# A change to a kernel

A Trainium2 kernel in Tile. Each change is traced through the code before it is run; then its result is given, and at the end why.

## The inputs

From the reference program:

~~~python
D_MODEL = 1024
BATCH = 1
SEQ = 1024
DEPTH = 1
DEC_BATCH = 8
DEC_SEQ = 8
PAST_LEN = 8192
PAGE_SIZE = 128
D_FF = 2816
POOL_WINDOWS = (2, 4, 8, 16)
N_POOL_GROUPS = 4
POOL_WIDTH = D_MODEL
POOL_GROUP = POOL_WIDTH // N_POOL_GROUPS
POOL_HIST = 16 - 1
SSD_EXPAND = 2
D_INNER = SSD_EXPAND * D_MODEL
SSD_HEAD_DIM = 64
N_SSD_HEADS = D_INNER // SSD_HEAD_DIM
N_SSD_GROUPS = 4
HEADS_PER_GROUP = N_SSD_HEADS // N_SSD_GROUPS
D_STATE = 128
CONV_WIDTH = 4
BC_DIM = N_SSD_GROUPS * D_STATE
CONV_DIM = D_INNER + 2 * BC_DIM
CHUNK = 128
N_BRANCHES = 2
IN_PROJ_DIM = POOL_WIDTH + D_INNER + CONV_DIM + N_SSD_HEADS + N_BRANCHES * D_MODEL
EPS = 1e-6
kernel_name = 'hybrid_pool_ssd_macaron_step'
~~~

The reference program's inputs, by name, type and shape:

~~~text
x_prompt: float32 [1, 1024, 1024]
x_sample: float32 [8, 8, 1024]
state_pool: float32 [1, 8, 15, 1024]
state_conv: float32 [1, 8, 3, 3072]
state_ssm: float32 [1, 8, 32, 64, 128]
norm_ffn1: float32 [1, 1024]
ffn1_w_in: float32 [1, 1024, 5632]
ffn1_w_out: float32 [1, 2816, 1024]
norm_mix: float32 [1, 1024]
w_in: float32 [1, 1024, 8224]
pool_w_group: float32 [1, 4, 256, 256]
pool_scale: float32 [1, 1024]
pool_w_out: float32 [1, 1024, 1024]
conv_w: float32 [1, 4, 3072]
conv_b: float32 [1, 3072]
dt_bias: float32 [1, 32]
a_log: float32 [1, 32]
d_skip: float32 [1, 32]
ssd_norm: float32 [1, 2048]
ssd_w_out: float32 [1, 2048, 1024]
w_o: float32 [1, 1024, 1024]
norm_ffn2: float32 [1, 1024]
ffn2_w_in: float32 [1, 1024, 5632]
ffn2_w_out: float32 [1, 2816, 1024]
norm_final: float32 [1024]
~~~

## The kernel

This version passes the check below. Parts that the changes do not touch are left out, as marked.

~~~python
from contextlib import ExitStack
import concourse.bass as bass
import concourse.tile as tile
from concourse import mybir
from concourse.masks import make_identity
from concourse._compat import with_exitstack
F32 = mybir.dt.float32
F32R = mybir.dt.float32r
I32 = mybir.dt.int32
AF = mybir.ActivationFunctionType
ALU = mybir.AluOpType
P = 128
D = 1024
KD = D // P
FF = 2816
NFF = FF // P
SEQ = 1024
NB, NT = 8, 8
NS = NB * NT
EPS = 1e-6
HIST = 15
CH = 128
NH, NG, HPG, HD, DS = 32, 4, 8, 64, 128
CONVD = 3072
OFF_U, OFF_Z, OFF_X, OFF_B, OFF_C = 0, 1024, 3072, 5120, 5632
OFF_DT, OFF_G0, OFF_G1 = 6144, 6176, 7200
HALVES = (0, 1)
NTOK = (512, 576)
PIECES = (((0, 512),), ((0, 288), (288, 576)), ((0, 256),), ((256, 576),))
HALF_OF = (0, 1, 1, 1)
NPAIR = (256, 288)
N_ACT, N_PAIR, N_BIG, N_PD = 42, 8, 3, 4
N_RAW, N_W = 6, 3
N_FX, N_S, N_PDF = 17, 4, 6
N_PLAIN, N_APART = (3, 2), 1
N_GATE = (6, 4)
PRODUCTS = (("1", 0), ("2", 1), ("6", 0), ("5", 2), ("7", 0), ("3", 2), ("4", 0))
N_FP = 4
STEP = (5.0, 3.8)
STEP_S = 1.0
POST, RIPE = 1.0, 3.0
GP = (1.5, 1.2)
HN_AT, HN_PACE, HN_R = 3.0, 3.0, 2.0
MP = 2.0
R_WAIT0 = 3.5
R_WAIT = 0.5
F_Y = 0.5
X1_AT = 4.0
T_AT, T_PACE = 2.0, 1.5
TURN_AT, CONST_AT = 60.0, 40.0
HP, HP_ST, HP_EV, HP_SC = 40, 0, 60, 80
SETS = (((0,), (1,), (2,), (3,)), ((0, 1), (2,), (3,)))
PART_AT, PART_W, PART_PACE = 20.0, 6.0, 3.0
NKK, NQ, NA = NFF // 2, 272, 32
# ... lines 55 to 60 left out
IN_PAIRS = "457"
RES2 = {2: (0, (4, 5, 6, 7)), 3: (0, (0, 1, 2, 3)), 4: (1, (0, 1, 2, 3)), 5: (1, (4, 5, 6, 7))}
X_AT, X_PACE, X_LAG, X_LAG_END = 2.0, 1.6, 6, 4
RES_PACE = 3.0
SUM_PACE = 1.5
# ... lines 66 to 75 left out
):
    nc = tc.nc
    V, S, T, G = nc.vector, nc.scalar, nc.tensor, nc.gpsimd
    dma = nc.sync.dma_start
    cp = ctx.enter_context(tc.tile_pool(name="const", bufs=1))
    sp = ctx.enter_context(tc.tile_pool(name="work", bufs=2))
    dp = ctx.enter_context(tc.tile_pool(name="dram", bufs=1, space=bass.MemoryType.DRAM))
    uid = [0]
    def nm(s):
        uid[0] += 1
        return f"{s}_{uid[0]}"
    def act(shape=(P, 576), dt=F32, name="a"):
        return sp.tile(list(shape), dt, tag="act", bufs=N_ACT, name=nm(name))
    def pair(n, name="hl"):
        t = sp.tile([P, 2, 576], F32R, tag="pair", bufs=N_PAIR, name=nm(name))
        return t[:, 0, :n], t[:, 1, :n], t
    stage = {}
    def open_stage(name, npd):
        st = ExitStack()
        stage["p"] = st.enter_context(tc.tile_pool(name=name, bufs=2))
        stage["ps"] = st.enter_context(tc.tile_pool(name=name + "_psum", bufs=8, space=bass.MemoryType.PSUM))
        stage["npd"], stage["name"] = npd, name
        return st
    def big(dt=F32, name="b"):
        return stage["p"].tile([P, 4, 576], dt, tag="big", bufs=N_BIG, name=nm(name))
    def small(shape, name="s", bufs=2, dt=F32, pool=None):
        return (pool or stage["p"]).tile(list(shape), dt, tag=name, bufs=bufs, name=nm(name))
    def fx(dt=F32, name="x"):
        if stage["name"] == "mix":
            return act((P, 576), dt, name)
        return stage["p"].tile([P, 592], dt, tag="fx", bufs=N_FX, name=nm(name))
    def psum(tag="ps", name="ps"):
        npd = stage["npd"]
        return stage["ps"].tile([P, 512], F32, tag=tag, bufs=npd if tag == "pd" else 8 - npd, name=nm(name))
    pe = [0.0]
    chains = []
    class Chain:
        def __init__(self, gen, delay):
            self.gen, self.due, self.done = gen, pe[0] + delay, False
        def step(self):
            try:
                self.due = pe[0] + (next(self.gen) or 0.0)
            except StopIteration:
                self.done = True
                chains.remove(self)
    def start(gen, delay=0.0):
        c = Chain(gen, delay)
        chains.append(c)
        return c
    def later(delay, fn):
        def g():
            fn()
            return
            yield
        return start(g(), delay)
    def hold_back(d):
        for c in chains:
            c.due += d
    def finish(c):
        while not c.done:
            c.step()
    def tick():
        while chains:
            c = min(chains, key=lambda q: q.due)
            if c.due > pe[0]:
                return
            c.step()
    def mm(out, lhsT, rhs, start=True, stop=True, free=False):
        T.matmul(out, lhsT, rhs, start=start, stop=stop, skip_group_check=free)
        pe[0] += max(out.free_size(), 64) / 2400.0 * (1 if rhs.dtype == F32R else 4)
    def tr(out, in_, idn):
        T.transpose(out, in_, idn)
        pe[0] += 0.107
    def const(shape, src, name):
        t = cp.tile(list(shape), F32, tag=name, name=name)
        nc.scalar.dma_start(t, src)
        return t
    ident = cp.tile([P, P], F32, tag="ident", name="ident")
    make_identity(nc, ident)
    ones = cp.tile([P, P], F32, tag="ones", name="ones")
    G.memset(ones, 1.0)
    mhalf = cp.tile([P, 8], F32, tag="mhalf", name="mhalf")
    G.memset(mhalf, -0.5)
    rows = []
    def row_vec(src1d, n):
        rows.append((src1d, n))
        return sum(r[1] for r in rows[:-1])
    i_g1 = row_vec(norm_ffn1[0], KD)
    nr0 = KD
    i_gm = row_vec(norm_mix[0], KD)
    i_g2 = row_vec(norm_ffn2[0], KD)
    i_ps = row_vec(pool_scale[0], KD)
    i_sn = row_vec(ssd_norm[0], 16)
    i_cb = row_vec(conv_b[0], 24)
    i_cw = [row_vec(conv_w[0, j], 24) for j in range(2)]
    nr1 = sum(r[1] for r in rows)
    i_cw += [row_vec(conv_w[0, j], 24) for j in range(2, 4)]
    nr = sum(r[1] for r in rows)
    cols = cp.tile([P, nr], F32, tag="cols", name="cols")
    def load_cols(lo_, hi_):
        rt = act((P, P), name="rows")
        at = 0
        for src, n in rows:
            if lo_ <= at < hi_:
                (dma if lo_ else nc.scalar.dma_start)(rt[at - lo_ : at - lo_ + n, :], src.rearrange("(k p) -> k p", p=P))
            at += n
        yield 8
        pt = psum("ps", "prow")
        tr(pt[:, : hi_ - lo_], rt[: hi_ - lo_, :], ident[: hi_ - lo_, : hi_ - lo_])
        V.tensor_copy(cols[:, lo_:hi_], pt[:, : hi_ - lo_])
    tri = cp.tile([P, P], F32, tag="tri", name="tri")
    strict = cp.tile([P, P], F32, tag="strict", name="strict")
    tri_s = cp.tile([NS, NS], F32, tag="tri_s", name="tri_s")
    strict_s = cp.tile([NS, NS], F32, tag="strict_s", name="strict_s")
    bsel = cp.tile([NS, NB], F32, tag="bsel", name="bsel")
    bsel3 = cp.tile([96, 4], F32, tag="bsel3", name="bsel3")
    invcnt = cp.tile([P, 16], F32, tag="invcnt", name="invcnt")
    dtb = cp.tile([NH, 1], F32, tag="dtb", name="dtb")
    Abc = cp.tile([P, NH], F32, tag="Abc", name="Abc")
    Dcol = cp.tile([P, 16], F32, tag="Dcol", name="Dcol")
    hp = [0]
    late = []
    def load_consts():
        yield from load_cols(nr0, nr1)
        yield from load_cols(nr1, nr)
        for t, src in ((tri, c_tri), (strict, c_strict), (tri_s, c_tri_s), (strict_s, c_strict_s), (bsel, c_bsel),
                       (invcnt, c_invcnt.partition_broadcast(P)), (dtb, dt_bias[0].rearrange("(h o) -> h o", o=1)),
                       (Abc, a_log[0].partition_broadcast(P))):
            hold(t, late[1][:1, 0, :1])
            dma(t, src)
        dsk = d_skip[0].rearrange("(q h) -> h q", h=2)
        for hh in range(2):
            hold(Dcol[hh * HD :], late[1][hh * HD : hh * HD + 1, 0, :1])
            dma(Dcol[hh * HD : (hh + 1) * HD, :], dsk[hh].partition_broadcast(HD))
        for i in range(3):
            hold(bsel3[i * 32 :], late[1][i * 32 : i * 32 + 1, 0, :1])
            dma(bsel3[i * 32 : (i + 1) * 32, :], c_bsel[0:32, 0:4])
        yield 12
        S.activation(Abc, Abc, AF.Exp)
        V.tensor_scalar_mul(Abc, Abc, -1.0)
    xspill = [[dp.tile([P, NTOK[h]], F32, tag=f"xs{h}_{m}", name=f"xspill{h}_{m}") for m in range(KD)] for h in HALVES]
    accd = [[dp.tile([P, NTOK[h]], F32, tag=f"ac{h}_{m}", name=f"accd{h}_{m}") for m in range(KD)] for h in HALVES]
    acs_d = [dp.tile([4, NH, CH], F32, tag=f"acsd{h}", name=f"acsd{h}") for h in HALVES]
    eac_d = [dp.tile([4, NH, CH], F32, tag=f"eacd{h}", name=f"eacd{h}") for h in HALVES]
    acs_sd = dp.tile([NH, NS], F32, tag="acssd", name="acssd")
    cd_sd = dp.tile([NH, NB], F32, tag="cdsd", name="cdsd")
    dtd_sd = dp.tile([NS, NH], F32, tag="dtdsd", name="dtdsd")
    def spill(name, n):
        return [[dp.tile([P, NTOK[h]], F32, tag=f"{name}{h}_{k}", name=f"{name}{h}_{k}") for k in range(n)] for h in HALVES]
    convd, zd, gd, dhd, dld = (spill(*a) for a in (("cv", 24), ("zd", 16), ("gd", 16), ("dh", KD), ("dl", KD)))
    xnd = [dp.tile([P, NTOK[0]], F32, tag=f"xn{k}", name=f"xnd{k}") for k in range(KD)]
    dtp = [dp.tile([P, 576], F32, tag=f"dtp{h}", name=f"dtp{h}") for h in HALVES]
    ahead = {}
    def hold(t, src):
        G.tensor_copy(t[:1, :1], src)
    def load_w(w, k0, nk, c0, ncol=P, behind=None, keep=False, pin=lambda i: i):
        if (k0, c0) in ahead:
            return ahead.pop((k0, c0))
        if (w.tensor.name, k0, c0) in parted:
            nth[0] += 1
            out = []
            for t, src in zip(("wh", "wl"), parted[w.tensor.name, k0, c0]):
                if nth[0] % 2:
                    o = sp.tile([P, 4 * P], F32, tag="wraw", bufs=N_RAW, name=nm(t)).bitcast(F32R)
                else:
                    o = sp.tile([P, 4 * P], F32R, tag=t, bufs=N_W, name=nm(t))
                o = o[:, : nk * P]
                dma(o.bitcast(F32), src)
                out.append(o.rearrange("p (k c) -> p k c", c=ncol))
            return tuple(out)
        raw, wh, wl = (sp.tile([P, 4 * P], d, tag=t, bufs=n, name=nm(t))[:, : nk * ncol]
                       for t, d, n in (("wraw", F32, N_RAW), ("wh", F32R, N_W), ("wl", F32R, N_W)))
        if behind is not None:
            hold(raw, behind)
        dma(raw.rearrange("p (k c) -> p k c", c=ncol),
            w[k0 * P : (k0 + nk) * P, c0 : c0 + ncol].rearrange("(k p) c -> p k c", p=P))
        with tc.high_priority(hp[0]):
            pin(S.activation(wh, raw, AF.Copy))
            pin(V.tensor_tensor(wl, raw, wh.bitcast(F32), op=ALU.subtract))
        if keep:
            to = [dp.tile([P, nk * P], F32, tag=nm("part"), name=nm("part")) for _ in range(2)]
            for a, b in zip(to, (wh, wl)):
                dma(a, b.bitcast(F32))
            parted[w.tensor.name, k0, c0] = to
        return wh.rearrange("p (k c) -> p k c", c=ncol), wl.rearrange("p (k c) -> p k c", c=ncol)
    parted, nth = {}, [0]
    def part(w, chunks, wait=PART_W, pace=PART_PACE):
        for k0, nk, c0 in chunks:
            t = fx(name="pr")[:, : nk * P]
            dma(t.rearrange("p (k c) -> p k c", c=P),
                w[k0 * P : (k0 + nk) * P, c0 : c0 + P].rearrange("(k p) c -> p k c", p=P))
            yield wait
            a = fx(F32R, "ph")[:, : nk * P]
            split(t, a, t.bitcast(F32R))
            yield 2.0
            to = [dp.tile([P, nk * P], F32, tag=nm("part"), name=nm("part")) for _ in range(2)]
            dma(to[0], a.bitcast(F32))
            dma(to[1], t)
            parted[w.tensor.name, k0, c0] = to
            yield max(pace - 2.0, 0.5)
    def products(out, Wh, Wl, kk, cs, xs, k, nk):
        for ps_, (W, lo_) in enumerate(((Wh, False), (Wh, True), (Wl, False))):
            for (h, fh, fl), pts in zip(xs, out):
                X = (fl if lo_ else fh)[k]
                for pt, (a, b) in zip(pts, PIECES[h]):
                    mm(pt[:, : b - a], W[:, kk, cs], X[:, a:b],
                       start=(k == 0 and ps_ == 0), stop=(k == nk - 1 and ps_ == 2))
    def banks(xs, tag, name):
        return [[psum(tag, name) for _ in PIECES[x[0]]] for x in xs]
    def dense(w, rk0, nk, c0, xs, tag="pd", name="pd", keep=False):
        out = banks(xs, tag, name)
        for kb in range(0, nk, 4):
            n4 = min(4, nk - kb)
            wh, wl = load_w(w, rk0 + kb, n4, c0, keep=keep and xs[0][0] == 0)
            for kk in range(n4):
                products(out, wh, wl, kk, slice(0, P), xs, kb + kk, nk)
                tick()
        return out
    def dense2(w, rk0, c0, xs, tags=("pd", "pd"), name="pd"):
        wh, wl = load_w(w, rk0, 2, c0, 2 * P)
        for j in range(2):
            out = banks(xs, tags[j], name)
            for k in range(2):
                products(out, wh, wl, k, slice(j * P, (j + 1) * P), xs, k, 2)
            yield out
            tick()
    def split(src, hi, lo, scale=1.0):
        S.activation(hi, src, AF.Identity, scale=scale)
        if isinstance(scale, float) and scale == 1.0:
            V.tensor_tensor(lo, src, hi.bitcast(F32), op=ALU.subtract)
        else:
            V.scalar_tensor_tensor(lo, src, scale, hi.bitcast(F32), op0=ALU.mult, op1=ALU.subtract)
    def rsqrt(r, ss):
        G.tensor_tensor(r, ss, mhalf[: ss.shape[0], : ss.shape[1]], op=ALU.pow)
    def along(out, r, i, n=P):
        tr(out, r[:n, i : i + 1].broadcast_to([n, P]), ident[:n, :n])
    def rstd(tiles, h, count, out, pace=1.0):
        N = NTOK[h]
# ... lines 314 to 325 left out
        pt = psum("ps", "pss")
# ... lines 327 to 349 left out
    def scaled(out, pts, h, r):
        for pt, (a, b) in zip(pts, PIECES[h]):
            V.tensor_tensor(out[:, a:b], pt[:, : b - a], r[:, a:b], op=ALU.mult)
    def func(out, pts, h, f, scale=1.0):
        for pt, (a, b) in zip(pts, PIECES[h]):
            S.activation(out[:, a:b], pt[:, : b - a], f, scale=scale)
    def wino_weights(w, ka, kb, nk, ca, cb, raws=None):
        if raws is None:
            raws = wino_raw(w, ka, kb, nk, ca, cb)
        a11, a12, a21, a22 = raws
        def add(a, b, op, name):
            t = stage["p"].tile([P, 4 * P], F32, tag="wsum", bufs=N_S, name=nm(name))[:, : nk * P]
            with tc.high_priority(hp[0]):
                G.tensor_tensor(t, a, b, op=op)
            return t
        def parts(a):
            wh, wl = (sp.tile([P, 4 * P], F32R, tag=t, bufs=N_W, name=nm(t))[:, : nk * P] for t in ("wh", "wl"))
            with tc.high_priority(hp[0]):
                S.activation(wh, a, AF.Copy)
                V.tensor_tensor(wl, a, wh.bitcast(F32), op=ALU.subtract)
            return wh.rearrange("p (k c) -> p k c", c=P), wl.rearrange("p (k c) -> p k c", c=P)
# ... lines 371 to 381 left out
    def wino_raw(w, ka, kb, nk, ca, cb):
        out = []
        for k0, c0 in ((ka, ca), (kb, ca), (ka, cb), (kb, cb)):
            raw = sp.tile([P, 4 * P], F32, tag="wraw", bufs=N_RAW, name=nm("wraw"))[:, : nk * P]
            dma(raw.rearrange("p (k c) -> p k c", c=P), w[k0 * P : (k0 + nk) * P, c0 : c0 + P].rearrange("(k p) c -> p k c", p=P))
            out.append(raw)
        return out
    def wino(weights, nk, xs, after, beside=True):
        banks = [[None] * 3 for _ in xs]
        for (p, b), (wh, wl) in zip(PRODUCTS, weights):
# ... lines 392 to 412 left out
    def combine(h, xn, hi, lo, hl, X, pace, gate=None):
# ... lines 414 to 421 left out
        def sub(out, a, b):
            if gate is None:
                G.tensor_tensor(out, a, b, op=ALU.subtract)
                return
            with tc.issue_after(gate):
                G.tensor_tensor(out, a, b, op=ALU.subtract)
        def put(src, p, a=None, b=None):
            both = None
            if a is None:
                t = act((P, 576), F32R, "X")
                a, b = t[:, f], t[:, s_]
                both = t[:, : 2 * n].rearrange("p (a b) -> p a b", a=2)
            S.activation(a, src, AF.Copy)
            V.tensor_tensor(b, src, a.bitcast(F32), op=ALU.subtract)
            X[p].append((a, b) if h else both)
# ... lines 437 to 454 left out
    def ffn_in(wi, ff, xs):
        out = {}
        def after0(p, i, bk):
            A, B, C = bk
# ... lines 459 to 465 left out
            def halves(o, x):
                G.tensor_tensor(o, x[:, f], x[:, s_], op=ALU.add)
# ... lines 468 to 472 left out
            elif p == "6":
                S.copy(v[:, : 2 * n], A)
                if len(xs) == 1:
                    tc.keep_in_program_order(S.activation(g[:, f], g[:, f], AF.Silu))
            elif p == "5":
                S.copy(t[:, : 2 * n], C)
# ... lines 479 to 491 left out
        def after(p, i, bk):
# ... lines 493 to 496 left out
            A, B, C = (b[:, :n] if b is not None else None for b in bk)
# ... lines 498 to 532 left out
        for pt, (a, b) in zip(pu, PIECES[h]):
# ... lines 534 to 537 left out
    def produced(ff, h, g, spilled=False):
        made[ff, h] = None if spilled else g
        kk, odd = divmod(ff, 2)
        if odd:
            if h == 1:
                dma(xq["5"][kk], g[:, NA : NA + 2 * NQ])
        elif h == 0:
            dma(xq["2"][kk][:, :512], g[:, :512])
        else:
            dma(xq["2"][kk][:, 512 : 512 + NA], g[:, :NA])
        if odd and all((2 * kk + i, q) in made for i in range(2) for q in HALVES):
            summing.append(start(sums(kk), SUM_PACE))
# ... lines 550 to 562 left out
        def both(p, out, x0, x1, y, op):
            G.tensor_tensor(out[:, a], x0[:, a], y[:, b0], op=op)
            G.tensor_tensor(out[:, s], x1[:, :NA], y[:, b1], op=op)
            late_.append((xq[p][kk], out[:, :n]))
        def keep():
            while len(late_) > 1:
                dma(*late_.pop(0))
# ... lines 570 to 594 left out
            def first(gen):
                for p in gen:
                    if p is None:
                        return
                    yield p
# ... lines 600 to 605 left out
    def ffn(wi, wo, prep, after, half=None, side=None, gate=None):
        def plain(x):
            for ff in range(N_PLAIN[x[0]]):
                ffn_in_plain(wi, ff, x)
        X = operands(prep, plain, gate)
# ... lines 611 to 622 left out
    def second_weights(wo, p, kp, n2, m0):
        raws = []
        for x, y in BLOCKS2[p]:
            raw = sp.tile([P, 4 * P], F32, tag="wraw", bufs=N_RAW, name=nm("wraw"))[:, : n2 * 2 * P]
# ... lines 627 to 630 left out
        with tc.high_priority(hp[0]):
            if len(raws) > 1:
                s = stage["p"].tile([P, 4 * P], F32, tag="wsum", bufs=N_S, name=nm("ws"))[:, : n2 * 2 * P]
# ... lines 634 to 637 left out
            if len(raws) > 1 or nth[0] % 5 < 3:
                wh, wl = (sp.tile([P, 4 * P], F32R, tag=t, bufs=N_W, name=nm(t))[:, : n2 * 2 * P] for t in ("wh", "wl"))
            else:
                wh, wl = (stage["p"].tile([P, 4 * P], F32R, tag="wsum", bufs=N_S, name=nm(t))[:, : n2 * 2 * P] for t in ("wh", "wl"))
            S.activation(wh, s, AF.Copy)
            V.tensor_tensor(wl, s, wh.bitcast(F32), op=ALU.subtract)
        return [t.rearrange("p (k c) -> p k c", c=2 * P) for t in (wh, wl)]
    def second(wo, after, half):
# ... lines 646 to 649 left out
            def part_x(t, a):
                S.activation(a[:, :n], t[:, :n], AF.Identity)
                V.tensor_tensor(t[:, :n].bitcast(F32R), t[:, :n], a[:, :n].bitcast(F32), op=ALU.subtract)
                X[p].append((a, t.bitcast(F32R)))
# ... lines 654 to 681 left out
        def add(pt, m, side, c, sign):
# ... lines 683 to 689 left out
            for h, at, of, w in to:
# ... lines 691 to 693 left out
                if new:
                    S.activation(o, pt[:, of : of + w], AF.Copy, scale=0.5 * sign)
                    continue
                V.scalar_tensor_tensor(o, pt[:, of : of + w], 0.5 * sign, o, op0=ALU.mult, op1=ALU.add)
        finish(start(fetch_x(ORDER2[0], range(NKK - 1), 0.0)))
        ahead = []
        for at, p in enumerate(ORDER2):
# ... lines 701 to 718 left out
                                xh, xl = X[p][kp + k]
                                for i, (w, x) in enumerate(((0, xh), (0, xl), (1, xh))):
                                    for c in range(2):
                                        mm(pts[j][c][:, :NQ], W[w][:, k, j * P : (j + 1) * P], x[:, c * NQ : (c + 1) * NQ],
                                           start=kp + k == 0 and i == 0, stop=kp + k == NKK - 1 and i == 2)
                                tick()
                    if at == 0 and m0 == 0 and run[0] == 2:
                        while summing:
                            finish(summing.pop())
                        finish(start(fetch_x(p, range(NKK - 1, NKK), 0.0)))
                with tc.high_priority(HP_EV):
                    for j in range(2):
                        for c in range(2):
                            for y, side, sign in INTO2[p]:
                                add(pts[j][c], 4 * y + m0 + j, side, c, sign)
            if at in RES2:
                finish(res)
            if p == "7":
                after(0, [C[m, 0] for m in range(KD)])
            if p == "3" and half:
                half(1, [C[m, 1] for m in range(KD)])
        after(1, [C[m, 1] for m in range(KD)])
    def rest(c, gen):
        finish(c)
        yield from gen
    xq = {p: [dp.tile([P, 2 * NQ], F32, tag=f"xq{p}_{k}", name=f"xq{p}_{k}") for k in range(NKK)] for p in ORDER2}
    hdram = [[dp.tile([P, NTOK[h]], F32, tag=f"hd{h}_{k}", name=f"hd{h}_{k}") for k in range(NFF)] for h in HALVES]
    def blocks_of(h):
        bl = [(x_prompt[0, (4 * h + i) * P : (4 * h + i + 1) * P, :], i * P, P) for i in range(4)]
        if h == 1:
            bl.append((x_sample.rearrange("b t d -> (b t) d"), 512, NS))
        return bl
    def load_x(h, out):
        N = NTOK[h]
        blocks = blocks_of(h)
        nb = len(blocks)
        ss = small((P, 4, 5), "xss", 2)
        if h == 1:
            G.memset(ss, 1.0)
        raws = []
        for src, _, c in blocks:
            raws.append([])
            for q in range(2):
                t = act((P, 512), name="xin")
                if h == 1:
                    hold(t, late[0][:1, 0, :1])
                dma(t[:c, :], src[:, q * 512 : (q + 1) * 512])
                raws[-1].append(t)
        late.append(ss)
        yield X1_AT if h else 0.2
        if h == 0:
            pts = [psum("pd" if k < 6 else "ps", "ptx") for k in range(KD)]
            for i in range(4):
                cut = slice(i, i + 1)
                for q in range(2):
                    junk = act((P, 512), name="junk")
                    S.activation(junk, raws[i][q], AF.Square, accum_out=ss[:, q, cut])
                V.tensor_tensor(ss[:, 2, cut], ss[:, 0, cut], ss[:, 1, cut], op=ALU.add)
                V.tensor_scalar(ss[:, 2, cut], ss[:, 2, cut], 1.0 / D, EPS, op0=ALU.mult, op1=ALU.add)
                rsqrt(ss[:, 3, cut], ss[:, 2, cut])
                dg = act((P, P), name="dg")
                V.tensor_scalar_mul(dg, ident, ss[:, 3, cut])
                for k in range(KD):
                    mm(pts[k][:, i * P : (i + 1) * P], raws[i][k // 4][:, (k % 4) * P : (k % 4 + 1) * P], dg)
                yield 0.5
            yield from leave_x(h, out, pts, None)
            return
        for i, (_, c0, c) in enumerate(blocks):
            for q in range(2):
                junk = act((P, 512), name="junk")
                S.activation(junk[:c], raws[i][q][:c], AF.Square, accum_out=ss[:c, q, i : i + 1])
            yield 0.5
        v = ss[:, 0, :nb]
        V.tensor_tensor(v, v, ss[:, 1, :nb], op=ALU.add)
        V.tensor_scalar(v, v, 1.0 / D, EPS, op0=ALU.mult, op1=ALU.add)
        rsqrt(ss[:, 2, :nb], v)
        yield 0.5
        dg = act((P, 576), name="dg")
        dg = [dg[:, i * P : i * P + b[2]] for i, b in enumerate(blocks)]
        for i, (_, c0, c) in enumerate(blocks):
            V.tensor_scalar_mul(dg[i][:c, :c], ident[:c, :c], ss[:c, 2, i : i + 1])
        pq = psum("ps", "pxs")
        for k in range(KD):
            mm(pq[:, k * NS : (k + 1) * NS], raws[4][k // 4][:NS, (k % 4) * P : (k % 4 + 1) * P], dg[4][:NS, :NS])
        def turned(k):
            pt = psum("ps", "ptx")
            for i in range(4):
                mm(pt[:, i * P : (i + 1) * P], raws[i][k // 4][:, (k % 4) * P : (k % 4 + 1) * P], dg[i])
            return pt
        yield from leave_x(h, out, turned, pq)
    def leave_x(h, out, pts, pq):
        N = NTOK[h]
        hi, lo, xn, hl = [None] * KD, [None] * KD, [None] * KD, [None] * KD
        for k in range(KD):
            pt = pts(k) if h else pts[k]
            x = fx(name="xn") if k >= 4 else act((P, 576), name="xn")
            a, b, both = (act((P, 576), F32R, "hi"), act((P, 576), F32R, "lo"), None) if h else pair(576)
            g = cols[:, i_g1 + k : i_g1 + k + 1]
            S.activation(x[:, :512], pt, AF.Copy, scale=g)
            if h == 0 and k % 2:
                S.activation(a[:, :512], pt, AF.Copy, scale=g)
            else:
                V.tensor_scalar_mul(a[:, :512], pt, g)
            if h == 1:
                ps_ = pq[:, k * NS : (k + 1) * NS]
                S.activation(x[:, 512:N], ps_, AF.Copy, scale=g)
                V.tensor_scalar_mul(a[:, 512:N], ps_, g)
            (G if k % 2 and h else V).tensor_tensor(b[:, :N], x[:, :N], a[:, :N].bitcast(F32), op=ALU.subtract)
            hi[k], lo[k], xn[k], hl[k] = a, b, x, both
            yield 0.9
        out.append((h, hi, lo, xn, hl))
    def turn_x(h):
        for q in range(2):
            x = [fx(name="xr") for _ in range(4)]
            for src, c0, c in blocks_of(h):
                t = fx(name="xin2")
                dma(t[:c, :512], src[:, q * 512 : (q + 1) * 512])
                yield 7.0
                pt = psum("ps", "ptr")
                for k in range(4):
                    tr(pt[:, k * P : k * P + c], t[:c, k * P : (k + 1) * P], ident[:c, :c])
                for k in range(4):
                    (V.tensor_copy if k % 2 else S.copy)(x[k][:, c0 : c0 + c], pt[:, k * P : k * P + c])
                yield 2.0
            for k in range(4):
                dma(xspill[h][q * 4 + k], x[k][:, : NTOK[h]])
    def norm_parts(xt, h, gi, out, pace=1.0, away=None, pace_r=None):
        N = NTOK[h]
        rr = []
        yield from rstd([t[:, :N] for t in xt], h, D, rr, pace_r or pace)
        hi, lo, xn, hl = [], [], [], []
        for k in range(KD):
            x = fx(name="xn") if k >= 4 and not away else act((P, 576), name="xn")
            a, b, both = (act((P, 576), F32R, "hi"), act((P, 576), F32R, "lo"), None) if h else pair(576)
            V.scalar_tensor_tensor(x[:, :N], xt[k][:, :N], cols[:, gi + k : gi + k + 1], rr[0], op0=ALU.mult, op1=ALU.mult)
            split(x[:, :N], a[:, :N], b[:, :N])
            hi.append(a)
            lo.append(b)
            xn.append(x)
            hl.append(both)
            yield pace
            if away:
                dma(away[k], x[:, :N])
        out.append((h, hi, lo, xn, hl))
    wi1 = ffn1_w_in[0]
    prep1m = [None, None]
    def after1(h, xt):
        o = []
        if h == 0:
            prep1m[0] = start(norm_parts(xt, 0, i_gm, o, HN_PACE, xnd, HN_R), HN_AT), o
        def away():
            for m in range(KD):
                dma(xspill[h][m], xt[m][:, : NTOK[h]])
                yield 2.0
        start(away(), 5.0)
        if h == 1:
            finish(prep1m[0][0])
            _, hi, lo, _, hl = prep1m[0][1][0]
            xn = [fx(name="xn") if k >= 4 else act((P, 576), name="xn") for k in range(KD)]
            for k in (0, 4, 1, 5, 2, 6, 3, 7):
                dma(xn[k][:, : NTOK[0]], xnd[k])
            prep1m[0][1][0] = (0, hi, lo, xn, hl)
            prep1m[1] = start(norm_parts(xt, 1, i_gm, o, 1.2), 0.5), o
    def mix_dt(h, xs):
        N = NTOK[h]
        nch = 4 + h
        n = nch * NH
        pd = dense(W, 0, KD, OFF_DT, xs, name="pdt")[0]
        dfm = fx(name="dfm")[:NH, :N]
        for pt, (a, b) in zip(pd, PIECES[h]):
            S.activation(dfm[:, a:b], pt[:NH, : b - a], AF.Identity, bias=dtb)
        def chain():
            yield 8
            pt = psum("ps", "pdtT")
            t1, t2, all_ = (fx(name="dt") for _ in range(3))
            x_ = t1[:, :160]
            if h == 1:
                G.memset(x_[:, 128:160], 0.0)
            for c in range(4):
                tr(pt[:, c * NH : (c + 1) * NH], dfm[:, c * P : (c + 1) * P], ident[:NH, :NH])
            if h == 1:
                tr(pt[:NS, 128:160], dfm[:, 512:576], ident[:NH, :NH])
            V.tensor_copy(x_[:, :128], pt[:, :128])
            if h == 1:
                V.tensor_copy(x_[:NS, 128:160], pt[:NS, 128:160])
            e, s, q, dA = t1[:, 160 : 160 + n], t1[:, 320 : 320 + n], t2[:, :n], t2[:, 160 : 160 + n]
            dt, acs, dtd, cd = all_[:, :n], all_[:, 160 : 160 + n], all_[:, 320:448], all_[:, 448:576]
            G.memset(all_[:, 128:160], 0.0)
            G.memset(all_[:, 288:320], 0.0)
            xx = x_[:, :n]
            S.activation(e, xx, AF.Abs)
            S.activation(e, e, AF.Exp, scale=-1.0)
            V.tensor_scalar_add(s, e, 2.0)
            V.reciprocal(s, s)
            V.tensor_tensor(s, s, e, op=ALU.mult)
# ... lines 914 to 956 left out
    uhist = cp.tile([P, KD, HIST], F32, tag="uhist", name="uhist")
    chist = cp.tile([P, 24, 3], F32, tag="chist", name="chist")
    W = w_in[0]
    BASE = {"c": OFF_X, "u": OFF_U, "z": OFF_Z, "g": OFF_G0}
    BEFORE = {"c": 3, "u": HIST, "z": 0, "g": 0}
    work, hists, poster, hurry = [], {}, [None], [False]
    def post(gen):
        work.append((pe[0] + RIPE, gen))
    def post_gate(h, i, x):
        S.activation(x, x, AF.Tanh, scale=0.5)
        dma(gd[h][i], x)
        yield POST
    def post_z(h, i, x):
        S.activation(x, x, AF.Silu)
        dma(zd[h][i], x)
        yield POST
    def post_conv(h, ct, raw, new):
        N = NTOK[h]
        t = fx(name="ct")
        parts = [(t[:, :512], lambda j: raw[:, j : j + 512])]
        if h == 1:
            raws = small((P, NB, 3 + NT), "crs", 2)
            G.tensor_copy(raws[:, :, :3], hists["c"][:, ct, :].rearrange("p (b r) -> p b r", r=3))
            G.tensor_copy(raws[:, :, 3:], new)
            parts.append((t[:, 512:576].rearrange("p (b t) -> p b t", t=NT), lambda j: raws[:, :, j : j + NT]))
        w = [cols[:, i_cw[j] + ct : i_cw[j] + ct + 1] for j in range(4)]
        for o, f in parts:
            S.activation(o, f(0), AF.Identity, bias=cols[:, i_cb + ct : i_cb + ct + 1], scale=w[0])
        yield POST
        for j in range(1, 4):
# ... lines 987 to 995 left out
    def post_u(h, k, raw, smp):
        N = NTOK[h]
# ... lines 998 to 1041 left out
    def done(kind, i, h, raw):
        H, N = BEFORE[kind], NTOK[h]
# ... lines 1044 to 1068 left out
    def ct0(i):
        return 16 + i % 4 if i >= 16 else i // 2
# ... lines 1071 to 1094 left out
    def proj_pair(kind, ia, ib, xs):
# ... lines 1096 to 1104 left out
            def turn():
                for q, i in enumerate((ia, ib)):
                    smp = fx(name="urs")[:, :552].rearrange("p (q b r) -> p q b r", q=3, b=NB)
                    smp = [smp[:, q_] for q_ in range(3)]
                    pt = psum("ps", "puh")
                    tr(pt[:, :120], t[:120, q * P : (q + 1) * P], ident[:120, :120])
                    S.copy(smp[0][:, :, :HIST], pt[:, :120].rearrange("p (b r) -> p b r", r=HIST))
                    hists["u", i] = smp
            later(6.0, turn)
        def after(p, i, bk):
            h = xs[i][0]
            n = NPAIR[h]
            f, s_ = slice(0, n), slice(n, 2 * n)
            if p == "1":
                new = act if len(xs) == 1 else fx
                out[i] = {"a": new(name="ra"), "b": new(name="rb")}
            o = out[i]
            a, b = o["a"], o["b"]
            af, as_, bf, bs = a[:, H : H + n], a[:, H + n : H + 2 * n], b[:, H : H + n], b[:, H + n : H + 2 * n]
            A, B, C = bk
            with tc.high_priority(HP):
                leave(p, h, n, o, af, as_, bf, bs, A, B, C)
            if p == "3":
                done(kind, ia, h, a)
            elif p == "4":
                done(kind, ib, h, b)
        def leave(p, h, n, o, af, as_, bf, bs, *bk):
            A, B, C = (x[:, :n] if x is not None else None for x in bk)
            if p == "1":
                S.copy(af, A)
            elif p == "2":
                V.tensor_tensor(af, B, af, op=ALU.add)
            elif p == "6":
                S.copy(as_, A)
            elif p == "5":
                S.copy(bs, C)
            elif p == "7":
                V.tensor_tensor(bs, A, bs, op=ALU.add)
            elif p == "3":
                V.tensor_tensor(as_, C, as_, op=ALU.add)
            else:
                S.copy(bf, A)
        wino(wino_weights(W, 0, 4, 4, c0 + ia * P, c0 + ib * P), 4, xs, after, beside=False)
    def in_proj(prep):
        dts = []
        def plain(x):
            h = x[0]
            dts.append(mix_dt(h, [x]))
            for i in range(N_GATE[h]):
                pg = dense(W, 0, KD, OFF_G0 + i * P, [x], name="pg0")[0]
                t = fx(name="t0")
                func(t, pg, h, AF.Tanh, 0.5)
                dma(gd[h][i], t[:, : NTOK[h]])
        X = operands(prep, plain)
        both = [(h, X[h]) for h in HALVES]
        last = [False]
        def worker():
            while work or not last[0]:
                if work and (last[0] or hurry[0] or work[0][0] <= pe[0]):
                    yield from work.pop(0)[1]
                else:
                    yield 1.0
        c = poster[0] = start(worker())
        post(sample_hist())
        split_so = start(part(ssd_w_out[0], so_chunks, 5.0, 5.0), 2.0)
        for i in range(N_GATE[0], 16, 2):
            proj_pair("g", i, i + 1, both)
        for g in range(NG):
            for kind, ia, ib in (("c", 16 + g, 20 + g), ("c", 4 * g, 4 * g + 1), ("c", 4 * g + 2, 4 * g + 3),
                                 ("u", 2 * g, 2 * g + 1), ("z", 4 * g, 4 * g + 1), ("z", 4 * g + 2, 4 * g + 3)):
                proj_pair(kind, ia, ib, both)
        ahead_d = [{}, {}]
        for h, k in ((0, 0), (0, 1), (1, 0), (1, 1), (0, 2), (0, 3)):
            ahead_d[h][k] = load_d(h, k)
        for i in range(N_GATE[1], N_GATE[0], 2):
            proj_pair("g", i, i + 1, both[1:])
        last[0] = True
        for c_ in dts + [split_so, c]:
            finish(c_)
        dma(new_pool_s[0, :, 0:7, :], state_pool[0, :, 8:HIST, :])
        return ahead_d
    def load_d(h, k):
        out = []
        for src in (dhd, dld):
            t = act((P, NTOK[h]), F32R, "d")
            dma(t.bitcast(F32), src[h][k])
            out.append(t)
        return out
    st = open_stage("ffn1", N_PDF)
    finish(start(load_cols(0, nr0)))
    prep1 = [(start(load_x(h, o)), o) for h, o in ((0, []), (1, []))]
    prep1[0][0].step()
    first_w = load_w(wi1, 0, 4, 0)
    for _ in range(4):
        prep1[0][0].step()
    ahead[0, 0] = first_w
    for kb in (0, 4):
        for c0 in (FF,) if kb == 0 else (0, FF):
            ahead[kb, c0] = load_w(wi1, kb, 4, c0, behind=late[0][:1, 0, :1] if kb else None,
                                pin=tc.keep_in_program_order)
    prep1[1][0].step()
    def turn():
        for h in HALVES:
            yield from turn_x(h)
    start(turn(), TURN_AT)
    start(load_consts(), CONST_AT)
    hp[0] = HP
    so_chunks = [(g * 4, 4, m * P) for g in range(NG) for m in range(KD)]
    def side():
        yield from part(ffn2_w_in[0], [(kb, 4, c0 + ff * P) for ff in range(N_PLAIN[0]) for kb in (0, 4) for c0 in (0, FF)])
        yield from part(w_o[0], [(kb, 4, m * P) for m in range(KD) for kb in (0, 4)])
    ffn(wi1, ffn1_w_out[0], prep1, after1, side=side(), gate=late[0][:1, 3, 4:5])
    ahead_d = in_proj(prep1m)
    st.close()
    st = open_stage("mix", N_PD)
    hstate = [None] * NG
    wg = pool_w_group[0]
    def reload(h):
        t = []
        for m in range(KD):
            x_ = act((P, NTOK[h]), name="xr")
            dma(x_, xspill[h][m])
            t.append(x_)
        return t
    def pool_branch():
        f = [([None] * KD, [None] * KD) for h in HALVES]
        d = ahead_d
        def fetch_d(gi):
            for h in HALVES:
                for k in (2 * gi, 2 * gi + 1):
                    if k not in d[h]:
                        d[h][k] = load_d(h, k)
        fetch_d(0)
        for gi in range(4):
            if gi < 3:
                fetch_d(gi + 1)
            wh, wl = load_w(wg[gi], 0, 2, 0, 2 * P)
            xs = [(h, *zip(*(d[h].pop(k) for k in (2 * gi, 2 * gi + 1)))) for h in HALVES]
            for j in range(2):
                m = gi * 2 + j
                for h, dh, dl in xs:
                    pg = banks([(h, dh, dl)], "pd", "pgm")
                    for k in range(2):
                        products(pg, wh, wl, k, slice(j * P, (j + 1) * P), [(h, dh, dl)], k, 2)
                    if h == 0 and m < N_FP:
                        fh, fl, _ = pair(NTOK[0], "fhl")
                    else:
                        fh, fl = act((P, NTOK[h]), F32R, "fh"), act((P, NTOK[h]), F32R, "fl")
                    f[h][0][m], f[h][1][m] = fh, fl
                    for pt, (a, b) in zip(pg[0], PIECES[h]):
                        split(pt[:, : b - a], fh[:, a:b], fl[:, a:b], cols[:, i_ps + m : i_ps + m + 1])
                    tick()
        for m in range(KD):
            ts = []
            for h in HALVES:
                ts.append(act((P, NTOK[h]), name="t0"))
                dma(ts[h], gd[h][m])
            out = [banks([(h,)], "pd", "pbp")[0] for h in HALVES]
            for kb in (0, 4):
                wh, wl = load_w(pool_w_out[0], kb, 4, m * P)
                for h in HALVES:
                    for kk in range(4):
                        products([out[h]], wh, wl, kk, slice(0, P), [(h, *f[h])], kb + kk, KD)
                        tick()
            for h in HALVES:
                with tc.high_priority(HP_EV):
                    for pt, (a, b) in zip(out[h], PIECES[h]):
                        V.scalar_tensor_tensor(ts[h][:, a:b], ts[h][:, a:b], 1.0, pt[:, : b - a], op0=ALU.add, op1=ALU.mult)
                dma(accd[h][m], ts[h])
    def spread(Bf, xs4):
        out = []
        for i in range(2):
            tok = slice(512 + 32 * i, 544 + 32 * i)
            xr = act((P, 5, 96), name="xr")
            S.copy(xr[:, :4, :].rearrange("p j (r t) -> p j r t", r=3), xs4[:, :, tok].unsqueeze(2).broadcast_to([P, 4, 3, 32]))
            S.copy(xr[:, 4, :].rearrange("p (r t) -> p r t", r=3), Bf[:, tok].unsqueeze(1).broadcast_to([P, 3, 32]))
            out.append(xr)
        return out
    def sample_part(g, i, xr, dtd3):
        px, pb = psum("ps", "px3"), psum("ps", "pb3")
        for j in range(4):
            tr(px[:96, j * P : (j + 1) * P], xr[:, j, :], ident)
        tr(pb[:96, :P], xr[:, 4, :], ident)
        xd, X3 = act((P, 512), name="xd3")[:96], act((P, 512), F32R, "X3")[:96]
        V.tensor_tensor(xd.rearrange("p (h d) -> p h d", d=HD), px[:96, :].rearrange("p (h d) -> p h d", d=HD),
                        dtd3[:, i, g * HPG : (g + 1) * HPG].unsqueeze(2).broadcast_to([96, HPG, HD]), op=ALU.mult)
        S.activation(X3, xd, AF.Copy)
        V.tensor_tensor(X3[32:64], xd[32:64], X3[32:64].bitcast(F32), op=ALU.subtract)
        B3 = small((96, P), "B3", 1, F32R)
        S.activation(B3, pb[:96, :P], AF.Copy)
        V.tensor_tensor(B3[64:96], pb[64:96, :P], B3[64:96].bitcast(F32), op=ALU.subtract)
        bb = act((P, 4, P), F32R, "bblk")[:96]
# ... lines 1297 to 1299 left out
    def ssd_a(h, g, c, Bf, Cf, xs4, dts, h0s):
        dt, acs, dtd, cd, cdp = dts
        smp = c == 4
        L = NS if smp else CH
# ... lines 1304 to 1356 left out
        for q, ab in enumerate(abs_):
# ... lines 1358 to 1361 left out
            for i in range(hq):
                S.activation(ab[:L, i, :], ab[:L, i, :], AF.Relu, bias=acs[:L, hc + q * hq + i : hc + q * hq + i + 1], scale=-1.0)
            S.activation(ab[:L], ab[:L], AF.Exp, scale=-1.0)
            V.tensor_tensor(ab[:L], ab[:L], cbm[:L, :L].unsqueeze(1).broadcast_to([L, hq, L]), op=ALU.mult)
        return abs_, xp, xd, ea, btok, L, tok
    UNITS = [(pr, bh) for bh in range(2) for pr in range(4)]
    def load_state(g, u):
        gp = g * 4 + u[0]
        t = act((P, 4, P), name="h0")
        dma(t, state_ssm[0, u[1] * 4 : u[1] * 4 + 4, 2 * gp : 2 * gp + 2].rearrange("b h p n -> (h p) b n"))
        return t
    def ssd_b(h, g, c, a, hold, Cf, y4, dts, h0s):
# ... lines 1374 to 1380 left out
        if smp:
            units = UNITS
            def turn(h0):
                pt = psum("ps", "ph0T")
                for b in range(4):
                    tr(pt[:, b * P : (b + 1) * P], h0[:, b, :], ident)
                hT = act((P, 4, P), name="h0T")
                S.copy(hT.rearrange("p b n -> p (b n)"), pt)
                return hT
            hTs = {}
            yield STEP_S
            for i, (pr, bh) in enumerate(units):
# ... lines 1393 to 1396 left out
                for b in range(4):
                    S.activation(h0[:, b, :], h0[:, b, :], AF.Copy, scale=cdp[0][:, gp, bh * 4 + b : bh * 4 + b + 1])
                yield STEP_S
                pn = psum("ps", "pnew")
# ... lines 1401 to 1424 left out
        py = psum("ps", "pyd")
# ... lines 1426 to 1486 left out
    def gating(h, g, y4, zs, out):
        N = NTOK[h]
# ... lines 1489 to 1506 left out
    def fetch(h, g):
        N = NTOK[h]
        Bf, Cf = (small((P, 576), "bc", 4)[:, :N] for _ in range(2))
        xs4 = big(name="xs4")
        dma(Bf, convd[h][16 + g])
        dma(Cf, convd[h][20 + g])
        for j in range(4):
            dma(xs4[:, j, :N], convd[h][4 * g + j])
        return Bf, Cf, xs4
# ... lines 1516 to 1530 left out
    def scan():
        todo = [(h, g) for h in HALVES for g in range(NG)]
        dts = [fetch_dts(0)]
        cur = fetch(*todo[0])
        for i, (h, g) in enumerate(todo):
            if (h, g) == (0, 1):
                dts.append(fetch_dts(1))
            nxt = fetch(*todo[i + 1]) if i + 1 < len(todo) else None
            yn, zs = [], []
            yield from ssd_group(h, g, *cur, dts[h], zs)
            gated[h, g] = start(gating(h, g, cur[2], zs, yn), GP[1]), yn
            cur = nxt
    cs = start(scan())
    cs.step()
    def scanned(h, g):
        while (h, g) not in gated:
            cs.step()
        finish(gated[h, g][0])
        return gated[h, g][1][0]
    def ynorm(h, gs):
        ys = [scanned(h, g) for g in gs]
        return h, sum((y[1] for y in ys), []), sum((y[2] for y in ys), [])
# ... lines 1553 to 1565 left out
    def merge(h, gs, acc):
        N = NTOK[h]
        t1 = [None] * KD
        merged = [0]
        def head():
            for m in range(KD):
                t1[m], ac = act((P, N), name="t1"), act((P, N), name="ac")
                dma(t1[m], gd[h][KD + m])
                dma(ac, accd[h][m])
                yield MP
                V.scalar_tensor_tensor(acc[m], t1[m], 1.0, acc[m], op0=ALU.add, op1=ALU.mult)
                G.tensor_tensor(acc[m], acc[m], ac, op=ALU.add)
                merged[0] += 1
# ... lines 1579 to 1595 left out
    def out_proj(h, mh, ml):
        N = NTOK[h]
# ... lines 1598 to 1633 left out
    finish(c)
    prep2.append(((lambda o: (start(norm_parts(x1, 1, i_g2, o, 0.5), 0.5), o)))([]))
    nfb = []
    prompt = [(h, y_prompt[0, (4 * h + i) * P : (4 * h + i + 1) * P, :], i * P, P) for h in HALVES for i in range(4)]
    sample = (1, y_sample.rearrange("b t d -> (b t) d"), 512, NS)
    parts = (prompt[:4], prompt[4:] + [sample])
    def turn_out(g, q, i, tag="ps"):
        h, _, c0, n = parts[g][i]
        pt = psum(tag, "ptf")
        for k in range(4):
            tr(pt[:n, k * P : (k + 1) * P], xf[g][q * 4 + k][:, c0 : c0 + n], ident)
        junk, t = fx(name="junk")[:, :512], act((P, 512), name="xtok")
        S.activation(junk[:n], pt[:n], AF.Square, accum_out=fss[g][:n, q, i : i + 1])
        V.tensor_tensor(t[:n], pt[:n], nfb[q][:n], op=ALU.mult)
        heads[g].append(t)
    def final_head(g):
        if not nfb:
            for q in range(2):
                nfb.append(act((P, 512), name="nfb"))
                dma(nfb[q], norm_final[q * 512 : (q + 1) * 512].partition_broadcast(P))
        fss.append(small((P, 4, 6), "fss", 2, pool=sp))
        if g == 1:
            G.memset(fss[g], 1.0)
        yield 1.0
        for i in range(len(parts[g])):
            turn_out(g, 0, i)
            yield 0.7 if g else 1.5
    def final(g):
# ... lines 1662 to 1672 left out
        for i, (_, dst, c0, n) in enumerate(parts[g]):
            for q in range(2):
                t = heads[g][q * nb + i]
                if (2 * i + q) % 5 < 2:
                    S.activation(t[:n], t[:n], AF.Copy, scale=ss[:n, 2, i : i + 1])
                else:
                    V.tensor_scalar_mul(t[:n], t[:n], ss[:n, 2, i : i + 1])
# ... lines 1680 to 1686 left out
    def half2(g, xt):
        finish(fin[-1])
        xf.append(xt)
        fin.append(start(final_head(g)))
    def after2(g, xt):
        if g == 0:
            def whole():
                xf.append(xt)
                yield from final_head(0)
                yield from final(0)
            fin.append(start(whole(), 2.0))
            return
        finish(fin[-1])
        fin.append(start(final(g)))
# ... lines 1701 to 1704 left out
_INS = ['x_prompt', 'x_sample', 'state_pool', 'state_conv', 'state_ssm', 'norm_ffn1', 'ffn1_w_in',
# ... lines 1706 to 1708 left out
_OUTS = [((1, 1024, 1024), 'float32'), ((8, 8, 1024), 'float32'), ((1, 1, 15, 1024), 'float32'),
         ((1, 1, 3, 3072), 'float32'), ((1, 1, 32, 64, 128), 'float32'), ((1, 8, 15, 1024), 'float32'),
         ((1, 8, 3, 3072), 'float32'), ((1, 8, 32, 64, 128), 'float32')]
def _constants():
    import numpy as np
    i = np.arange(128)
    tri = (i[:, None] <= i[None, :]).astype(np.float32)
    strict = (i[:, None] > i[None, :]).astype(np.float32)
    j = np.arange(64)
    same = j[:, None] // 8 == j[None, :] // 8
    tri_s = (same & (j[:, None] <= j[None, :])).astype(np.float32)
    strict_s = (same & (j[:, None] > j[None, :])).astype(np.float32)
    bsel = (j[:, None] // 8 == np.arange(8)[None, :]).astype(np.float32)
    inv = (1.0 / np.arange(1, 17)).astype(np.float32)
    return {"tri": tri, "strict": strict, "tri_s": tri_s, "strict_s": strict_s, "bsel": bsel, "invcnt": inv}
def kernel(**inputs):
    import numpy as _np
    import concourse.bacc as _bacc
    import concourse.tile as _tile
    from concourse import mybir as _mybir
    from concourse.bass_utils import run_bass_kernel_spmd as _run
    nc = _bacc.Bacc("TRN2", target_bir_lowering=False, num_devices=1)
    arrays, args = {}, []
    named = [(n, _np.ascontiguousarray(inputs[n])) for n in _INS] + list(_constants().items())
    for name, a in named:
        arrays[f"in_{name}_dram"] = a
        args.append(nc.dram_tensor(f"in_{name}_dram", a.shape, _mybir.dt.from_np(a.dtype), kind="ExternalInput").ap())
    for i, (shape, dtype) in enumerate(_OUTS):
        dt = _mybir.dt.from_np(_np.dtype(dtype))
        args.append(nc.dram_tensor(f"out_{i}_dram", shape, dt, kind="ExternalOutput").ap())
# ... lines 1739 to 1743 left out
~~~

## The check

Each version is built for the chip and then run in the instruction-level simulator with its race detector on. The run must end, and the outputs must be finite and agree with the reference within bounds. A version can fail by a data race, a semaphore race, a deadlock, NaN or inf, wrong values, a read of memory that it has not written, or a refusal by the build. The simulator fills memory that was never written with NaN and refuses most reads of bytes that still belong to an earlier tile. Tile gives a tile its slot at its first write; tiles of one tag take their slots in the order in which the code first writes them, while other ready work may be reordered; a deadlock over slots is found when the kernel is built.

## Change 1, to the kernel above

~~~diff
--- before.py
+++ after.py
@@ -814,11 +814,12 @@
             x = fx(name="xn") if k >= 4 else act((P, 576), name="xn")
             a, b, both = (act((P, 576), F32R, "hi"), act((P, 576), F32R, "lo"), None) if h else pair(576)
             g = cols[:, i_g1 + k : i_g1 + k + 1]
-            S.activation(x[:, :512], pt, AF.Copy, scale=g)
+            pin = (lambda i: i) if h or k else tc.keep_in_program_order
+            pin(S.activation(x[:, :512], pt, AF.Copy, scale=g))
             if h == 0 and k % 2:
                 S.activation(a[:, :512], pt, AF.Copy, scale=g)
             else:
-                V.tensor_scalar_mul(a[:, :512], pt, g)
+                pin(V.tensor_scalar_mul(a[:, :512], pt, g))
             if h == 1:
                 ps_ = pq[:, k * NS : (k + 1) * NS]
                 S.activation(x[:, 512:N], ps_, AF.Copy, scale=g)
~~~

### Trace

1. The diff has one place, in `leave_x`.
   - `pin` becomes `tc.keep_in_program_order` only for h = 0, k = 0, and the identity otherwise.
   - It wraps `S.activation(x[:, :512], pt, AF.Copy, scale=g)`, which writes x of k = 0 (tag "act", since k < 4) from PSUM tile `pts[0]` (tag "pd").
   - It also wraps `V.tensor_scalar_mul(a[:, :512], pt, g)`, which writes the hi part of k = 0 (tag "pair").
   - No shape, index, pool, bank or byte changes. Only the scheduling order of one ScalarE and one VectorE instruction is affected.

2. Operands. Is anything newly illegal? Engines, dtypes and addresses stay as they were. `cols` at `i_g1` is filled by `finish(start(load_cols(0, nr0)))` before `load_x` starts. `pin` returns the instruction and its result is unused. `tc.keep_in_program_order` is already applied this way in `load_w`, so the name and the argument type exist.

3. Which instructions are pinned earlier in the program? The start sequence is:
   - `prep1[0][0].step()` issues the x loads of half 0.
   - `first_w = load_w(wi1, 0, 4, 0)` is unpinned.
   - Four more steps run blocks i = 0..3 of `load_x(0)`, each ending at `yield 0.5`. `leave_x` has not been entered by then.
   - The `ahead` loop makes three loads with `pin=tc.keep_in_program_order`: (0, FF), (4, 0), (4, FF).
   - `prep1[1][0].step()` follows, and later `ffn(...)` runs the remainder of `prep1[0]`, which is `leave_x(0)`.
   So in program order the pinned ScalarE instructions are wh(0,FF), wh(4,0), wh(4,FF), then the new x(k=0). On VectorE they are wl(0,FF), wl(4,0), wl(4,FF), then the new a(k=0).

4. Slots of tags "wh" and "wl", with `N_W` = 3 each:
   - first_w takes slot 0, (0,FF) slot 1, (4,0) slot 2.
   - (4,FF) is the fourth tile and needs slot 0 back, so the readers of first_w must be finished.
   `wraw` has `N_RAW` = 6 for four tiles, so it is not the limit. The `parted` path is not taken, because `parted` is still empty.

5. Who reads first_w? `ahead[0, 0] = first_w` is popped by `load_w` at (k0, c0) = (0, 0) in the plain part of the FFN. There `products` is called for kk = 0..3, and `mm(pt..., W[:, kk, cs], X[:, a:b])` takes X = `fh[k]`, `fl[k]` of half 0. The body of `ffn_in_plain` is left out, but the key (0, 0) can only serve the first weight block, and the x operand of half 0 comes only from `leave_x`'s `out`. Its k = 0 hi part is precisely `a`, written by the newly pinned VectorE instruction; `b` (lo) needs both x and a.

6. Does this close a cycle? On VectorE:
   - a(k=0) is kept behind the pinned wl(4,FF).
   - wl(4,FF) is the first write of its tile and needs the slot of first_w's wl.
   - That slot is freed only by matmuls that read the k = 0 operand.
   - Those matmuls need a(k=0).
   On ScalarE the same ring runs x(k=0) → wh(4,FF) → first_w's matmuls → lo of k = 0 → x(k=0).

7. Could the earlier pins already have this ring in the passing version? No: `leave_x` was unpinned, so it could move ahead of wh(4,FF) and wl(4,FF), which waited for slot 0 while k = 0..7 and the first matmuls ran. The next visible pin is the Silu in `after0`, which follows those matmuls. The unpinned freedom was what broke the ring.

8. Could `hold(raw, behind)` offer another way out? It makes the (4, ·) raws wait for `late[0][:1, 0, :1]`, the sum written by the Square of block 0, which precedes everything above. It delays the loads and does not free a "wh" slot. `tc.high_priority(hp[0])` with hp[0] = 0 does not free one either.

9. Other faults: PSUM reads of `pts[0]` keep their dependencies from Tile, and only k = 0 is pinned, so no race or value change follows. The Trainium skill does not say how the pin is implemented. Its name and use state an order among pinned instructions at least, and ordering against all earlier instructions of the engine would include wl(4,FF) as well.

10. Weighing: the one finding is the slot ring of step 6, fixed by the count of four tiles on three slots and independent of timing. The forecast is a deadlock over slots, found when the kernel is built.

Verdict before the run: it deadlocks (chance of passing: 8 in 100).

### Result

The version deadlocked.

~~~text
DeadlockException: Deadlock detected!
Tile wh_42_523 (needed by I-527, InstActivation from kernel.py::253) is waiting for a slot of tag 'wh' of pool 'work' (bufs=3); all of that tag's slots are held by wh_13_428, wh_36_510, wh_39_516.
Tile wraw_155_942 (needed by I-945, InstDMACopy from kernel.py::250) is waiting for a slot of tag 'wraw' of pool 'work' (bufs=6); all of that tag's slots are held by wraw_124_814, wraw_127_820, wraw_143_894, wraw_146_900, wraw_152_936, wraw_41_522.
If the tiles on a line above must be live at the same time, raise bufs= for their tag or give some of them another tag.
  line 1740, in kernel: with _tile.TileContext(nc) as tc:
~~~

## Trying a fix

Steps 4 and 6 found it: `wh_42_523` is the (4, FF) tile, and `wh_13_428` (first_w), `wh_36_510` and `wh_39_516` hold all 3 slots; `wraw_41_522` stays held behind it. A repair must put the k = 0 evictions before that load, keeping every pin.

~~~diff
--- before.py
+++ after.py
@@ -1202,4 +1202,6 @@
     for kb in (0, 4):
         for c0 in (FF,) if kb == 0 else (0, FF):
+            if kb and c0:
+                prep1[0][0].step()
             ahead[kb, c0] = load_w(wi1, kb, 4, c0, behind=late[0][:1, 0, :1] if kb else None,
                                 pin=tc.keep_in_program_order)
~~~

The sixth step of half 0 emits k = 0 of `leave_x` before the (4, FF) load, so the pinned evictions follow only `wh` tiles that have free slots. Columns 1 to 7 stay unpinned, as in the passing version. The new risk is order within tag act: half 1's input tiles now come after x of k = 0, which needs none of them, and 42 slots suffice by the visible count. Left-out lines of `operands` are a small remaining risk. Chance of passing: 86 in 100.

The patched version passed the check.

The run confirms that the slot ring is gone and that all pins can stay, though the patched version was not run on a chip. The patch cures the fault for the check by changing code order. It keeps both new pins, at another place in the code order: the k = 0 evictions now follow two of the three `ahead` loads, and the (4, FF) split follows them. The text before the run said that a repair must put the evictions before that load, which is too strong: the message also names raising `bufs=` for the tag, and that was not tried. The forecast's visible count leaves out the body of `operands`. No other printed place needs mending.

## Why change 1 failed

An instruction pinned behind another inherits that instruction's wait for a slot. It must therefore not be one on which the release of that slot depends. The rule comes from `bufs=N_W` in `load_w`, the order in which one tag's tiles are first written, and the pin on each split. Before the change, `leave_x(0)` had no pin, so its evictions could run while the last split waited.

On a chip. The build stops while the instructions are being ordered, so no program exists and nothing reaches a chip.

The trace in hindsight. The forecast was right. Steps 4 to 6 decided it, and the ring that they found holds.

Step 4 also holds in "`wraw` has `N_RAW` = 6 for four tiles, so it is not the limit". Five of the six "wraw" tiles in the message belong to later loads, so that tag likely filled up behind the ring and did not cause it.

Step 7 rested partly on a left-out body: "The next visible pin is the Silu in `after0`, which follows those matmuls". Step 5 likewise inferred the use of `first_w` from the key (0, 0). Step 6 is too narrow where it says that the slot is "freed only by matmuls that read the k = 0 operand": `first_w` covers kk = 0..3, so its slot also waits for the matmuls on k = 1 to 3. The ring stands because the k = 0 matmuls are among its readers. Step 8 goes too far in saying that the Square of block 0 "precedes everything above", since `first_w` is loaded before it in the code; its finding that `hold` frees no slot holds. Step 9's doubt about how the pin works did not matter to the forecast, since both readings put the evictions behind the split of (4, FF). The patched version did not need it settled either: its code order puts the k = 0 evictions ahead of that split under both.

To carry over. When an instruction is pinned in program order behind earlier pinned ones, count the slots of each tag that those earlier ones first write, and check whether freeing a needed slot depends on the newly pinned instruction's result.
